# Block with attention, gated linear recurrence, output projection and squared-ReLU MLP

A Trainium2 kernel in Tile, and a series of changes to it. Each change is traced through the code, then its result is given.

The kernel normalises the input, projects it on PE with fp32 operands split into `hi` and `lo` parts (three matmuls per step), and feeds attention, a gated recurrence, an output projection and a squared-ReLU MLP. `stream` walks the jobs in `JOBS`, two 512-column blocks per job and eight `passed()` calls per block. Each call counts down the steps queued by `after`, so that weight splits, gates, transposes and loads fall between the matmuls, while `interleave` mixes first-half attention into the same stream. Tiles come from pools whose tags have fixed slots, and PSUM tiles come from `BANKS`. Tile adds the data waits, and `manual_schedule` with `ORDERED` keeps PE, Activation, DVE and SP in code order through the stream.

## The inputs

The reference program's inputs, by name, type and shape:

~~~text
x: float32 [1, 2048, 1024]
mix_norm_pre: float32 [1, 1024]
mix_norm_post: float32 [1, 1024]
mlp_norm_pre: float32 [1, 1024]
mlp_norm_post: float32 [1, 1024]
w_in: float32 [1, 1024, 2560]
conv_w: float32 [1, 4, 512]
conv_b: float32 [1, 512]
w_rgate: float32 [1, 8, 64, 64]
b_rgate: float32 [1, 512]
w_igate: float32 [1, 8, 64, 64]
b_igate: float32 [1, 512]
lru_lambda: float32 [1, 512]
w_out: float32 [1, 1024, 1024]
w_ff_in: float32 [1, 1024, 4096]
w_ff_out: float32 [1, 4096, 1024]
~~~

## The kernel

This version passes the check below. Parts that the changes do not touch are left out, as marked.

~~~python
import collections
import contextlib
import numpy as np
import concourse.bass as bass
import concourse.tile as tile
from concourse import mybir
F32 = mybir.dt.float32
F32R = mybir.dt.float32r
AF = mybir.ActivationFunctionType
ALU = mybir.AluOpType
PSUM = bass.MemoryType.PSUM
DRAM = bass.MemoryType.DRAM
P = 128
S = 2048
D = 1024
KT = D // P
TB = 512
NTB = S // TB
HD = 64
NP = 4
NQ = S // P
DFF = 4096
HT = 1024
FT = DFF // P
FC = 2
NC = 4
MR = P // NC
NBH = HT // TB
NQH = HT // P
SQ2PI = 0.7978845608028654
EPS = 1e-6
NEG = -1.0e30
def f32(ap):
    return ap.bitcast(F32)
def by_residue(ap):
    return ap.rearrange("p (c m) -> p c m", c=NC)
def in_time(ap):
    return ap.rearrange("p (m c) -> p c m", c=NC)
def split(nc, hi, lo, src, lo_eng=None):
    return (nc.scalar.copy(out=hi, in_=src),
            (lo_eng or nc.vector).tensor_tensor(out=lo, in0=src, in1=f32(hi), op=ALU.subtract))
def rsqrt_mean(nc, pool, ss, k, name, eps, e=None):
    v = e or nc.vector
    ms = pool.tile([P, k], F32, tag="rs_ms", bufs=2, name=f"ms_{name}")
    sd = pool.tile([P, k], F32, tag="rs_sd", bufs=2, name=f"sd_{name}")
    r0 = pool.tile([P, k], F32, tag="rs_r0", bufs=2, name=f"r0_{name}")
    t = pool.tile([P, k], F32, tag="rs_t", bufs=2, name=f"t_{name}")
    r = pool.tile([P, k], F32, tag="rs_r", bufs=4, name=f"r_{name}")
# ... lines 49 to 62 left out
def sumsq(nc, p, acc, src, name):
    junk = p.tile([P, src.shape[-1]], mybir.dt.bfloat16, tag="junk", bufs=1, name=f"junk_{name}")
    nc.scalar.activation(out=junk, in_=src, func=AF.Square, accum_out=acc)
class Project:
    def __init__(self, tc, p, pa, pl, bank, cst, scr, x, xT, g1, w_in):
        self.tc, self.nc, self.p, self.pa, self.bank, self.cst, self.scr = tc, tc.nc, p, pa, bank, cst, scr
        self.x, self.xT, self.w_in, self.pl, self.norm = x, xT, w_in, pl, {}
        self.h, self.bc, self.lo, self.due = [None] * NBH, [None] * NBH, tc.nc.gpsimd, []
        self.g1 = p.tile([P, KT], F32, tag="g1", name="g1_sb")
        self.g1_d = g1
    def load_w(self, hf, ct, lo_eng=None, px=None, now=False):
        nc, p = self.nc, px or self.p
        hi = p.tile([P, KT, P], F32R, tag="wH", bufs=4 if px else 2, name=f"wH{hf}_{ct}")
        lo = p.tile([P, KT, P], F32R, tag="wL", bufs=4 if px else 2, name=f"wL{hf}_{ct}")
        for half in range(2):
            k0 = half * (KT // 2)
            raw = (px or self.pa).tile([P, KT // 2, P], F32, tag="wraw", bufs=6 if px else 2, name=f"wraw{hf}_{ct}_{half}")
            nc.sync.dma_start(out=raw, in_=self.w_in[ct, :, k0:k0 + KT // 2, :])
            args = hi[:, k0:k0 + KT // 2, :], lo[:, k0:k0 + KT // 2, :], raw, lo_eng or self.lo
            if px or now:
                split(nc, *args)
            else:
                self.split_later(8 + half, *args)
        return hi, lo
    def load_start(self, ct, px):
        nc, p = self.nc, px
        hi = p.tile([P, KT, P], F32R, tag="wH", bufs=4, name=f"wH0_{ct}")
        lo = p.tile([P, KT, P], F32R, tag="wL", bufs=4, name=f"wL0_{ct}")
        raws = [p.tile([P, KT // 2, P], F32, tag="wraw", bufs=6, name=f"wraw0_{ct}_{i}") for i in range(2)]
        jobs = list(START)
        def weights(k):
            while jobs and jobs[0][0] <= k:
                _, k0, k1 = jobs.pop(0)
                raw = raws[k0 // (KT // 2)][:, k0 % (KT // 2):k0 % (KT // 2) + k1 - k0, :]
                nc.sync.dma_start(out=raw, in_=self.w_in[ct, :, k0:k1, :])
                split(nc, hi[:, k0:k1, :], lo[:, k0:k1, :], raw)
        self.load_x(0, px, weights)
        return hi, lo
    def load_norm(self, tb, px=None):
        nc, p = self.nc, self.p
        n = TB // P
        parts = 1 if px else 2
        w = D // parts
        ss = p.tile([P, 2, n], F32, tag="ss", bufs=2, name=f"ss{tb}")
        for j in range(n):
            for i in range(parts):
                if px:
                    t = px.tile([P, D], F32, tag="xn", bufs=4, name=f"xn{tb}_{j}")
                else:
                    t = self.pa.tile([P, TB], F32, tag="t512", bufs=3, name=f"xn{tb}_{j}_{i}")
                nc.sync.dma_start(out=t, in_=self.x[tb * TB + j * P:tb * TB + (j + 1) * P, i * w:(i + 1) * w])
                nc.scalar.activation(out=t, in_=t, func=AF.Square, accum_out=ss[:, i, j:j + 1])
        if parts == 2:
            nc.vector.tensor_tensor(out=ss[:, 0, :], in0=ss[:, 0, :], in1=ss[:, 1, :], op=ALU.add)
        self.norm[tb] = rsqrt_mean(nc, p, ss[:, 0, :], n, f"x{tb}", self.cst["eps"], nc.gpsimd if px else None)
    def load_x(self, tb, px=None, also=None):
        nc, p = self.nc, self.p
        cs = slice(tb * TB, (tb + 1) * TB)
        row = self.h[tb % NBH] = []
        b = tb % NBH
        raws = {}
        def load(k):
            if k < KT - SH:
                raw = p.tile([P, TB], F32, tag=f"hL{b}_{k + SH}", bufs=1, name=f"xr{tb}_{k}")
            elif px and not b:
                raw = p.tile([P, TB], F32, tag=f"hL1_{k + SH - KT}", bufs=1, name=f"xr{tb}_{k}")
            elif px:
                raw = px.tile([P, TB], F32, tag="xl", bufs=2, name=f"xr{tb}_{k}")
            else:
                raw = self.pa.tile([P, TB], F32, tag="t512", bufs=3, name=f"xr{tb}_{k}")
            nc.sync.dma_start(out=raw, in_=self.xT[k, :, cs])
            raws[k] = raw
        def upper(k):
            hi = p.tile([P, TB], F32R, tag="hH", bufs=2 * KT, name=f"hH{tb}_{k}")
            lo = p.tile([P, TB], F32R, tag=f"hL{b}_{k}", bufs=1, name=f"hL{tb}_{k}")
            nc.scalar.activation(out=hi, in_=raws[k], func=AF.Identity, scale=self.g1[:, k:k + 1])
            row.append((hi, lo))
        def lower(k):
            hi, lo = row[k]
            nc.vector.scalar_tensor_tensor(out=lo, in0=raws[k], scalar=self.g1[:, k:k + 1], in1=f32(hi),
                                           op0=ALU.mult, op1=ALU.subtract)
        for k in range(KT):
            if px:
                load(k)
                if tb == 0 and k == 0:
                    nc.sync.dma_start(out=self.g1, in_=self.g1_d)
                upper(k)
                lower(k)
                if also:
                    also(k)
            else:
                for n, fn in ((k // 2 if k < KT - SH else 6, load), (5 + k, upper), (6 + k, lower)):
                    self.after(n, lambda k=k, fn=fn: fn(k))
    def spread_norm(self, tb, px=None):
        nc, r, dg, pbc = self.nc, self.norm[tb], [], []
        bcast = self.p.tile([P, TB], F32, tag="bc", bufs=2, name=f"bc{tb}")
        def made(j):
            dg.append((px or self.pa).tile([P, P], F32, tag="dg", bufs=2 if px else 1, name=f"dg{tb}_{j}"))
            nc.vector.tensor_scalar(out=dg[j], in0=self.cst["ident"], scalar1=r[:, j:j + 1], scalar2=None, op0=ALU.mult)
        def spread(j):
            if j == 0:
                pbc.append(self.bank("X", f"pbc{tb}"))
            nc.tensor.matmul(pbc[0][:, j * P:(j + 1) * P], self.cst["ones"], dg[j], start=True, stop=True)
            if j == TB // P - 1:
                nc.scalar.copy(out=bcast, in_=pbc[0])
        for j in range(TB // P):
            if px:
                made(j)
                spread(j)
            else:
                self.after(8 + j, lambda j=j: made(j))
                self.after(9 + j, lambda j=j: spread(j))
        self.bc[tb % NBH] = bcast
    def product(self, hf, ct, w, b, tag="P"):
        hi, lo = w
        pe = self.nc.tensor
        z = self.bank(tag, f"z{hf}_{ct}_{b}")
        for k in range(KT):
            hh, hl = self.h[b][k]
            pe.matmul(z, hi[:, k, :], hh, start=(k == 0), stop=False)
            pe.matmul(z, hi[:, k, :], hl, start=False, stop=False)
            pe.matmul(z, lo[:, k, :], hh, start=False, stop=(k == KT - 1))
            yield z
    def stored(self, kind, hf, pr, b, z):
# ... lines 187 to 190 left out
        zn = self.pa.tile([P, TB], F32, tag="t512", bufs=3, name=f"zn{n}")
# ... lines 192 to 195 left out
        if kind != "v":
            zh = self.pa.tile([P, TB], F32R, tag="zh", bufs=1, name=f"zh{n}")
            zl = self.pa.tile([P, TB], F32R, tag="zl", bufs=1, name=f"zl{n}")
            dst = scr[kind][hf][pr]
            def store(a, t):
                for u in range(2):
                    nc.sync.dma_start(out=f32(dst[u, a, :, cs]), in_=f32(t[u * HD:(u + 1) * HD, :]))
# ... lines 203 to 206 left out
        def turned():
# ... lines 208 to 211 left out
            vs = self.pa.tile([P, TB // P, 2, 2, HD], F32R, tag="vst", bufs=1, name=f"vs{n}")
            self.split_later(1, vs[:, :, :, 0, :], vs[:, :, :, 1, :], ptv)
            self.after(4, lambda: nc.sync.dma_start(out=f32(scr["v"][hf][pr][cs, :].rearrange("(n p) c -> p n c", p=P)),
                                                    in_=f32(vs.rearrange("p n u a c -> p n (u a c)"))))
        self.after(6, turned)
    def after(self, n, fn):
        self.due.append([n, fn])
    def split_later(self, n, hi, lo, src, lo_eng=None):
        def lower():
            ins = (lo_eng or self.nc.vector).tensor_tensor(out=lo, in0=src, in1=f32(hi), op=ALU.subtract)
            if lo_eng is self.nc.gpsimd:
                self.cst["pool"] = ins
        self.after(n, lambda: self.nc.scalar.copy(out=hi, in_=src))
        self.after(n + 1, lower)
    def passed(self):
        for d in self.due:
            d[0] -= 1
        now = [d for d in self.due if d[0] <= 0]
        self.due = [d for d in self.due if d[0] > 0]
        for _, fn in now:
            fn()
    def stream(self, jobs, first_w, between):
        first = {"q": 0, "k": 4, "v": 8, "x": 12, "g": 16}
        jobs = [(int(t[0]), [(t[i], int(t[i + 1])) for i in range(1, len(t), 2)]) for t in jobs.split()]
        tiles = [(hf, kind, i) for hf, ts in jobs for kind, i in ts]
        loaded = {tiles.pop(0): first_w}
        def load():
            if tiles:
                hf, kind, i = tiles.pop(0)
                loaded[hf, kind, i] = self.load_w(hf, first[kind] + i)
        for hf, ts in jobs:
            for b in range(NBH):
                for kind, i in ts:
                    if b == 0:
                        load()
                    between(hf, kind, i, b)
                    for n, last in enumerate(self.product(hf, first[kind] + i, loaded[hf, kind, i], b)):
                        self.passed()
                        if n < KT - 1:
                            yield
                    if kind in "qkv":
                        self.stored(kind, hf, i, b, last)
                    elif kind == "x":
                        self.convolved(hf, i, b, last, 10)
                    else:
                        self.gated(hf, i, b, last)
                    yield
        while self.due:
            self.passed()
    def recurrent_consts(self, conv_w, conv_b, w_r, b_r, w_i, b_i, lam):
        nc, p = self.nc, self.pl
        v, s, g = nc.vector, nc.scalar, nc.gpsimd
        self.cw = p.tile([P, 4, 4], F32, tag="cw", name="cw")
        nc.gpsimd.dma_start(out=self.cw, in_=conv_w)
        vec = self.vec = {}
        for nm, a in (("cb", conv_b), ("br", b_r), ("bi", b_i), ("lam", lam)):
            vec[nm] = p.tile([P, 4], F32, tag=f"vec_{nm}", name=f"vec_{nm}")
            nc.gpsimd.dma_start(out=vec[nm], in_=a)
        self.bd = {}
        for nm, a in (("r", w_r), ("i", w_i)):
            t = self.bd[nm] = p.tile([P, 4, P], F32, tag=f"bd_{nm}", name=f"bd_{nm}")
# ... lines 273 to 275 left out
        sp = p.tile([P, 6, 4], F32, tag="sp", name="sp")
# ... lines 277 to 290 left out
        self.ncs = p.tile([P, 4], F32, tag="ncs", name="ncs")
        self.pcs = p.tile([P, 4], F32, tag="pcs", name="pcs")
# ... lines 293 to 297 left out
        self.tail = p.tile([P, 4, 3], F32, tag="tail", name="tail")
        v.memset(self.tail, 0.0)
        self.state = p.tile([P, 4], F32, tag="state", name="state")
        v.memset(self.state, 0.0)
    def begin(self, w, px):
        z = {}
        def product(k, c, b, tag):
            for z[k, c, b] in self.product(0, (12 if k == "x" else 16) + c, w[(12 if k == "x" else 16) + c], b, tag):
                self.passed()
        def followed(c, b, wait):
            self.convolved(0, c, b, z["x", c, b], wait, px)
            self.gated(0, c, b, z["g", c, b], px)
        def first():
            self.spread_norm(0, px)
            followed(0, 0, 9)
            followed(1, 0, 20)
        def second():
            self.spread_norm(1, px)
            self.convolved(0, 0, 1, z["x", 0, 1], 9, px)
        for c in range(2):
            product("x", c, 0, "B")
            product("g", c, 0, "T")
        self.after(5, first)
        product("x", 0, 1, "P")
        product("g", 0, 1, "P")
        self.after(3, second)
        product("x", 1, 1, "B")
        self.gated(0, 0, 1, z["g", 0, 1], px)
        product("g", 1, 1, "T")
        followed(1, 1, 24)
    def convolved(self, hf, c, b, zx, wait, px=None):
# ... lines 329 to 331 left out
        xr = p.tile([P, TB + 3], F32, tag="xr", bufs=1, name=f"xr{n}")
        s.copy(out=xr[:, 0:3], in_=self.tail[:, c, :])
        v.tensor_tensor(out=in_time(xr[:, 3:TB + 3]), in0=by_residue(zx), in1=by_residue(self.bc[b]), op=ALU.mult)
        xc = p.tile([P, TB], F32, tag="xc", bufs=2 if p is self.pl else 1, name=f"xc{n}")
        self.xc[c, b], self.open[hf, c, b] = xc, None
        def taps():
            s.copy(out=self.tail[:, c, :], in_=xr[:, TB:TB + 3])
            s.activation(out=xc, in_=xr[:, 3:TB + 3], func=AF.Identity, scale=self.cw[:, c, 3:4],
                         bias=self.vec["cb"][:, c:c + 1])
        def sums():
            for t in (2, 1, 0):
                v.scalar_tensor_tensor(out=xc, in0=xr[:, t:t + TB], scalar=self.cw[:, c, t:t + 1], in1=xc,
                                       op0=ALU.mult, op1=ALU.add)
# ... lines 345 to 347 left out
        else:
            self.after(1, taps)
            self.after(3, sums)
        self.after(wait, lambda: self.opened(hf, c, b, p, px))
    def opened(self, hf, c, b, p, px):
        nc, vec, xc = self.nc, self.vec, self.xc[c, b]
        v, s, pe = nc.vector, nc.scalar, nc.tensor
        n = f"{hf}_{c}_{b}"
        pr = self.bank("X", f"pr{n}")
        pe.matmul(pr, self.bd["r"][:, c, :], xc, start=True, stop=True)
        r, i, th, a2 = [p.tile([P, TB], F32, tag=t, bufs=1, name=f"{t}{n}") for t in ("lr", "li", "lt", "la")]
        def gate_r():
            s.activation(out=r, in_=pr, func=AF.Tanh, scale=0.5, bias=vec["br"][:, c:c + 1])
        def gate_i():
            pi = self.bank("O" if px else "P", f"pi{n}")
            pe.matmul(pi, self.bd["i"][:, c, :], xc, start=True, stop=True)
            acts = [
                lambda: s.activation(out=i, in_=pi, func=AF.Tanh, scale=0.5, bias=vec["bi"][:, c:c + 1]),
                lambda: s.activation(out=th, in_=r, func=AF.Tanh, scale=self.pcs[:, c:c + 1], bias=self.pcs[:, c:c + 1]),
                lambda: s.activation(out=r, in_=r, func=AF.Exp, scale=self.ncs[:, c:c + 1], bias=self.ncs[:, c:c + 1]),
                lambda: s.activation(out=a2, in_=r, func=AF.Square)]
            for fn in acts[1:] + acts[:1] if not px else acts:
                fn()
        def weight():
            v.scalar_tensor_tensor(out=th, in0=a2, scalar=1.0, in1=th, op0=ALU.add, op1=ALU.mult)
            v.scalar_tensor_tensor(out=i, in0=i, scalar=1.0, in1=xc, op0=ALU.add, op1=ALU.mult)
        def root():
            s.activation(out=th, in_=th, func=AF.Sqrt, scale=0.25)
        def state():
            v.tensor_tensor(out=i, in0=i, in1=th, op=ALU.mult)
            v.tensor_tensor_scan(out=xc, data0=r, data1=i, initial=self.state[:, c:c + 1], op0=ALU.mult, op1=ALU.add)
            v.tensor_copy(out=self.state[:, c:c + 1], in_=xc[:, TB - 1:TB])
            ends = self.open.pop((hf, c, b))
            if ends:
                ends()
        gate_r()
        for wait, fn in ((3, gate_i), (5, weight), (6, root), (8, state)):
            if px:
                fn()
            else:
                self.after(wait, fn)
    def gated(self, hf, c, b, zg, px=None):
        nc, p, xc = self.nc, px if px and c % 2 else self.pl, self.xc[c, b]
        v, s = nc.vector, nc.scalar
        n = f"{hf}_{c}_{b}"
        gr = p.tile([P, TB], F32, tag="gr", bufs=1, name=f"gr{n}")
        v.tensor_tensor(out=gr, in0=zg, in1=self.bc[b], op=ALU.mult)
        ge = p.tile([P, TB], F32, tag="ge", bufs=1, name=f"ge{n}")
        steps = [
# ... lines 397 to 399 left out
            lambda: v.scalar_tensor_tensor(out=ge, in0=ge, scalar=1.0, in1=gr, op0=ALU.add, op1=ALU.mult)]
        for wait, fn in zip((1, 2, 3, 5), steps):
            if px:
                fn()
            else:
                self.after(wait, fn)
        def ends():
            v.scalar_tensor_tensor(out=by_residue(ge), in0=by_residue(ge), scalar=0.5, in1=in_time(xc), op0=ALU.mult,
                                   op1=ALU.mult)
            nc.gpsimd.dma_start(out=scr_cols(self.scr["mix"][hf][4 + c], b), in_=ge)
# ... lines 410 to 413 left out
def scr_cols(t, b):
    return t[:, b * TB:(b + 1) * TB]
def attention(tc, p, bank, cst, scr, hf, mask_a_d, mask_b_d, pj, pw=None, px=None):
# ... lines 417 to 419 left out
    NK = (hf + 1) * HT
    NX = 2 * (hf + 1)
    mask_a = p.tile([P, 2 * P], F32, tag="mask_a", name=f"mask_a{hf}")
    nc.sync.dma_start(out=mask_a, in_=mask_a_d)
    mask_b = p.tile([P, NX * P], F32, tag="mask_b", name=f"mask_b{hf}")
    nc.sync.dma_start(out=mask_b, in_=mask_b_d[:, (4 - NX) * P:])
    def runs(t):
        return t.rearrange("p (i c n m) -> p i n c m", c=NC, n=4, m=MR)
    def transpose_split(blocks, dst_h, dst_l, name):
        t = bank("pT", f"pT{hf}_{name}")
        for i, blk in enumerate(blocks):
            pe.transpose(t[:, i * P:(i + 1) * P], blk, ident)
        split(nc, dst_h, dst_l, t[:, 0:len(blocks) * P])
    def across(t, i):
        a = t[:, (i - 1) * TB + 3 * MR:(i + 1) * TB]
        return bass.AP(a.tensor, a.offset, [list(a.ap[0]), [3 * P + MR, 2], [P, NC], [1, MR]])
    def twice(t):
        row, *rest = [list(x) for x in t.ap]
        return bass.AP(t.tensor, t.offset, [row, [0, 2], *rest])
    def probs(part, n):
        tags, bufs, n = (("thA", "tlA"), 1, n) if part == "A" else (("thB", "tlB"), 2, n)
        return [p.tile([P, (8 if hf else n) * P], F32R, tag=t, bufs=bufs, name=f"{t}{hf}") for t in tags]
    def fold(dst, o, pat, **kw):
        t = p.tile([HD, TB], F32, tag="fold", bufs=1, name="fold")
        s.copy(out=t, in_=o[HD:P, :])
        v.tensor_tensor(out=dst, in0=o[0:HD, :].rearrange(pat, **kw), in1=t.rearrange(pat, **kw), op=ALU.add)
    def softmax_rows(st, u, cols, sp, sm, parts, mask, name):
        neg = p.tile([P, len(parts)], F32, tag="neg", bufs=4, name=f"neg{name}")
# ... lines 448 to 456 left out
        def exps(parts=list(parts)):
            for j, (c0, w) in enumerate(parts):
                s.activation(out=sm[:, c0:c0 + w], in_=sm[:, c0:c0 + w], func=AF.Exp, bias=neg[:, j:j + 1],
                             accum_out=st[:, 1, u, cols[j]:cols[j] + 1])
        return exps
    def head_loads(pr, u):
        n_ = f"{hf}_{2 * pr + u}"
        qs = pw.tile([P, HT], F32R, tag="w", bufs=WB, name=f"qs{n_}") if hf else p.tile([P, HT], F32R, tag="qs", bufs=2, name=f"qs{n_}")
        if px:
            kh, kl = [px.tile([P, NK], F32R, tag="r", bufs=4, name=f"k{x}{n_}") for x in "hl"]
        else:
            kh, kl = [p.tile([P, NK], F32R, tag=f"k{x}", bufs=2, name=f"k{x}{n_}") for x in "hl"]
        vb = p.tile([P, NX * NC, P], F32R, tag="vb", bufs=1 + hf, name=f"vb{n_}")
        qa = (pw or p).tile([P, HT], F32R, tag="w" if hf else "qa", bufs=WB if hf else 1, name=f"qa{n_}")
        yield qs, kh, kl, vb, qa
        nc.sync.dma_start(out=f32(qs), in_=f32(scr["q"][hf][pr][u].rearrange("a c t -> c a t")))
        def by_runs():
            for i in range(NBH):
                v.tensor_copy(out=qa[:, i * TB:(i + 1) * TB].rearrange("p (n c m) -> p n c m", c=NC, m=MR), in_=runs(qs)[:, i])
# ... lines 476 to 486 left out
    def load_vb(pr, u, x, vb):
        nc.sync.dma_start(out=f32(vb[:, x * NQH:(x + 1) * NQH, :]),
                          in_=f32(scr["v"][x][pr].rearrange("(g p) d -> p g d", p=P)[:, :, u * P:(u + 1) * P]))
    def pair_loads(pr):
        n_ = f"{hf}_{pr}"
        st = {k: pj.tile([P, 2, 2, NQH], F32, tag=f"st{k}", bufs=2, name=f"st{k}{n_}") for k in "AB"}
        na = pj.tile([P, HT], F32, tag="na", bufs=2, name=f"na{n_}")
        nb = pj.tile([P, HT], F32, tag="nb", bufs=1 + hf, name=f"nb{n_}")
        return st, na, nb
    def values_a(pr):
        n_ = f"{hf}_{pr}"
        va = p.tile([P, NQH + hf, 2 * P], F32R, tag="va", bufs=1, name=f"va{n_}")
# ... lines 499 to 507 left out
    def units(pr):
        env = {}
        def pair_env():
            if not env:
                env["st"], env["na"], env["nb"] = pair_loads(pr)
        def head(u):
            def get(rest=True):
                pair_env()
                if u not in env:
# ... lines 517 to 526 left out
        def part_a(u, b):
# ... lines 528 to 531 left out
            def scores(b2):
# ... lines 533 to 536 left out
                sm = p.tile([P, TB], F32, tag="sm", bufs=SMB[hf], name=f"sm{n_}_{n0}")
# ... lines 538 to 555 left out
                return softmax_rows(env["st"]["A"], u, (n0, n0 + 1), sp, sm, parts, mask_a, f"{n_}_{n0}")
            def turn(b2):
                if "p" not in loc:
                    loc["p"] = probs("A", 8)
# ... lines 560 to 580 left out
        def part_b(u, c):
# ... lines 582 to 590 left out
            def scores(i):
# ... lines 592 to 594 left out
                if i == 0 or hf:
                    loc["s"] = (bank("S", f"SB{n_}_{c}_{i}"),
                                p.tile([P, TB], F32, tag="sm", bufs=SMB[hf], name=f"smB{n_}_{c}_{i}"))
# ... lines 598 to 606 left out
                if i or hf:
                    cols = [(i + 1 - len(parts) + j) * NC + c for j in range(len(parts))]
                    return softmax_rows(env["st"]["B"], u, cols, sp, sm, parts, mask_b, f"B{n_}_{c}_{i}")
            def turn(k):
                if "p" not in loc:
                    loc["p"] = probs("B", 7 if hf else 3)
# ... lines 613 to 638 left out
        def ending():
            return join(pr, env["st"], env["na"], env["nb"])
        return todo, ending, [head(u) for u in range(2)]
    def join(pr, st, na, nb):
        R = 2 * NQH
        dma = (g if hf else nc.sync).dma_start
        sas = [pj.tile([P, 4, 4, NC], F32, tag="sa", bufs=2, name=f"sa{hf}_{pr}_{k}") for k in range(2)]
        for k, sa in enumerate(sas):
            v.tensor_tensor(
                out=sa, in1=cst["sel"][:, 0:NC].unsqueeze(1).unsqueeze(1).to_broadcast([P, 4, 4, NC]), op=ALU.mult,
                in0=st["A"][:, k].rearrange("p u (i n) -> p n (u i)", n=4).unsqueeze(3).to_broadcast([P, 4, 4, NC]))
        yield
        yield
        pst = bank("o", f"pst{hf}_{pr}")
        for k, sa in enumerate(sas):
            for n in range(4):
                pe.matmul(pst[0:R, k * P + n * MR:k * P + (n + 1) * MR], sa[:, n].rearrange("p a c -> p (a c)"), cst["sel"][:, NC:],
                          start=True, stop=True)
            pe.transpose(pst[0:R, (2 + k) * P:(3 + k) * P], st["B"][:, k].rearrange("p u n -> p (u n)"), ident)
        yield
        mA, dA, mB, dB = [pst[0:R, i * P:(i + 1) * P] for i in range(4)]
        jt = (pj.tile([P, TB], F32, tag="jt", bufs=1, name=f"jt{hf}_{pr}") if hf else
              p.tile([P, 2, TB], F32, tag="co", bufs=1, name=f"jt{hf}_{pr}")[:, 0])
# ... lines 662 to 678 left out
        def weights(b):
            cc = (pw or p).tile([P, 2, TB], F32, tag="w" if hf else "co", bufs=WB if hf else 1, name=f"co{hf}_{pr}_{b}")
# ... lines 681 to 706 left out
SMB = (3, 4)
WB = 5
RB = 4
GB = 6
SB = 4
BANKS = {"P": 2, "X": 1, "B": 2, "T": 2, "O": 1}
RINGS = {"A": "PPX", "C": "TTO"}
class Shared:
    def __init__(self, pg, bank):
        self.pg, self.bank = pg, bank
    def r(self, name, shape=(P, 4, TB)):
        return self.px.tile(list(shape), F32, tag="r", bufs=RB, name=name)
    def w(self, name, shape=(P, D)):
        return self.px.tile(list(shape), F32, tag="w", bufs=WB, name=name)
    def pair(self, name, shape):
        return [self.pg.tile(list(shape), F32R, tag=f"f{x}", bufs=GB, name=f"{name}{x}") for x in "HL"]
    def s(self, name, shape, dt=F32):
        return self.pg.tile(list(shape), dt, tag="s", bufs=SB, name=name)
def split_there(nc, hi, lo, lo_eng=None):
    split(nc, hi, lo, f32(lo), lo_eng)
def load_w_out(tc, p, w_out, hf, order, cst, between, later=None):
    nc = tc.nc
    wo = {}
    for k in reversed(order):
        wo[k] = [p.tile([P, D], F32R, tag=f"wo{x}{k}", name=f"wo{x}{hf}_{k}") for x in "HL"]
    for k in order:
        hi, lo = wo[k]
        between()
        with tc.issue_after(cst["load"].ins) if hf else contextlib.nullcontext():
            nc.sync.dma_start(out=f32(lo), in_=w_out[k])
        for i in range(2):
            ds = slice(i * TB, (i + 1) * TB)
            if later:
                later(14 + 2 * i, hi[:, ds], lo[:, ds], f32(lo[:, ds]))
            else:
                split_there(nc, hi[:, ds], lo[:, ds])
    return wo
class Norm:
    def __init__(self, nc, p, name, bufs=4):
        self.nc, self.st = nc, p.tile([P, 7], F32, tag="nm", bufs=bufs, name=f"nm_{name}")
        self.first, self.second = self.st[:, 0:1], self.st[:, 1:2]
    def half(self):
        e, st = self.nc.vector, self.st
        e.tensor_scalar(out=st[:, 2:3], in0=self.first, scalar1=1.0 / D, scalar2=EPS, op0=ALU.mult, op1=ALU.add)
        e.tensor_scalar(out=st[:, 3:4], in0=st[:, 2:3], scalar1=-0.5, scalar2=None, op0=ALU.mult)
# ... lines 752 to 771 left out
class OutProj:
# ... lines 773 to 780 left out
    def product(self, t, i, mx):
        pe, order = self.nc.tensor, self.order
        o = self.sh.bank("AC"[i], f"m{self.hf}_{t}_{i}")
        ds = slice(i * TB, (i + 1) * TB)
        for k in order:
            (mh, ml), (wh, wl) = mx[k], self.wo[k]
            pe.matmul(o, mh, wh[:, ds], start=(k == order[0]), stop=False)
            pe.matmul(o, mh, wl[:, ds], start=False, stop=False)
            pe.matmul(o, ml, wh[:, ds], start=False, stop=(k == order[-1]))
        return o
    def load(self, t):
        tt = self.hf * NQH + t
        xt = self.sh.w(f"xt{tt}")
        self.nc.sync.dma_start(out=xt, in_=self.x[tt * P:(tt + 1) * P, :])
        return xt
# ... lines 796 to 823 left out
LEFT = {1: "A11", 2: "A12", 3: "S4", 4: "A22", 5: "S1", 6: "S2", 7: "S3"}
RIGHT = {1: "B11", 2: "B21", 3: "B22", 4: "T4", 5: "T1", 6: "T2", 7: "T3"}
def sums_left(e, a11, a12, a21, a22, s1, s2, s3, s4):
    e(s1, a21, a22, ALU.add)
    e(s2, s1, a11, ALU.subtract)
    e(s3, a11, a21, ALU.subtract)
    e(s4, a12, s2, ALU.subtract)
def sums_right(e, b11, b12, b21, b22):
    e(b11, b12, b11, ALU.subtract)
    e(b12, b22, b12, ALU.subtract)
    e(b22, b22, b11, ALU.subtract)
    e(b21, b21, b22, ALU.subtract)
class Factors:
    EARLY, LATE = ("B11", "B21", "T3"), ("T2", "T4", "T1", "B22")
    def __init__(self, nc, sh, hf, pH):
        self.nc, self.sh, self.hf, self.H = nc, sh, hf, {}
        R = {k: sh.r(f"h2r{hf}_{k}", (P, KH, TB)) for k in ("12", "21", "11", "22")}
        self.R = [[R["11"], R["12"]], [R["21"], R["22"]]]
        self.tiles(pH, self.EARLY)
    def tiles(self, pH, names):
        for b in names:
            self.H[b] = [pH.tile([P, KH, TB], F32R, tag=f"h{x}{b}", name=f"h{x}{b}_{self.hf}") for x in "HL"]
    def split(self, b, src, cs, e=None):
        return split(self.nc, self.H[b][0][:, :, cs], self.H[b][1][:, :, cs], src[:, :, cs], lo_eng=e)
    def columns(self, ident, t, h2):
# ... lines 849 to 870 left out
    def sums(self, e, cs):
        (b11, t3), (b21, _) = self.R
        e.tensor_tensor(out=b11[:, :, cs], in0=t3[:, :, cs], in1=b11[:, :, cs], op=ALU.add)
        e.tensor_tensor(out=b21[:, :, cs], in0=b21[:, :, cs], in1=b11[:, :, cs], op=ALU.subtract)
# ... lines 875 to 885 left out
SCR = {m: i for i, m in enumerate((1, 2, 4, 5, 6, 7, 3))}
SCR_B = {5: 0, 7: 1, 4: 2, 6: 3}
AHEAD = {0: (1, 2, 7, 6, 5, 3, 4), 1: (1, 2, 7, 6, 5, 3, 4), 2: (1, 2)}
def mlp_in(tc, sh, scr, hf, H, w1, w2, place):
    nc = tc.nc
    v, s, g, pe = nc.vector, nc.scalar, nc.gpsimd, nc.tensor
    def pair(j):
        n = f"{hf}_{j}"
        raw = []
        f = {}
        def load(f):
            if hf and j < 2:
                return None, None
            t = place[j] if f == 0 and j < 2 else sh.w(f"w1r{n}_{f}", (P, KT, P))
            nc.sync.dma_start(out=t, in_=w1[2 * j + f])
            return t[:, 0:KH], t[:, KH:KT]
        def factor(m, src):
            f[m] = sh.pair(f"f{n}_{m}", (P, KH, P))
            kept = [(scr["f"][j, m][i], f32(t).rearrange("p k t -> p (k t)")) for i, t in enumerate(f[m])] if m in AHEAD.get(j, ()) else []
# ... lines 905 to 911 left out
        def product(o, m, start):
            hi, lo = f[m]
            bh, bl = H[RIGHT[m]]
            for k in range(KH):
                pe.matmul(o, hi[:, k], bh[:, k], start=start and k == 0, stop=False, skip_group_check=True)
                pe.matmul(o, hi[:, k], bl[:, k], start=False, stop=False, skip_group_check=True)
                pe.matmul(o, lo[:, k], bh[:, k], start=False, stop=k == KH - 1, skip_group_check=True)
        def act(z, src):
            s.activation(out=z, in_=src, func=AF.Relu)
            s.activation(out=z, in_=z, func=AF.Square)
        def add(t, o):
            v.tensor_tensor(out=t, in0=o, in1=t, op=ALU.add)
# ... lines 924 to 973 left out
        A = sh.r(f"as{n}")
# ... lines 975 to 981 left out
    def w2_sums(e):
        j = todo.pop(0)
        W = sh.r(f"w2s{j}")
# ... lines 985 to 998 left out
TURNS = [(0, 0, 1, 1), (1, 1, 0, 0, 1, 1, 0, 1, 0, 0, 1, 1), (0, 0, 1, 1, 0, 0, 1, 1, 0, 1, 0, 0, 1, 1)]
def mlp_out(tc, sh, p, cst, scr, hf, w2, g4, out):
# ... lines 1001 to 1008 left out
    def factors(m, j):
        parts = load(m, j)
        for hi, lo in parts:
            split_there(nc, hi, lo)
        return [*parts[0], *parts[1]]
    def load(m, j):
        n = f"{hf}_{m}_{j}"
        at = j if hf else (m_at[m] * NJ + j) % 4
        parts = []
        for x, src in (("a", scr["a"][hf][j][:, SCR[m]]),
                       ("b", scr["w2"][j][:, plain[m]] if m in plain else scr["b"][j][:, SCR_B[m]])):
            if at < GB // 2:
                hi, lo = sh.pair(f"{x}{n}", (P, TB))
            elif at < (GB + SB // 2) // 2:
                hi, lo = [sh.s(f"{x}{n}{y}", (P, TB), F32R) for y in "HL"]
            else:
                hi, lo = [p.tile([P, TB], F32R, tag="e", bufs=4 * NJ - 2 * GB - SB, name=f"{x}{n}{y}") for y in "HL"]
            with tc.issue_after(cst["load"].ins) if "load" in cst else contextlib.nullcontext():
                cst["load"] = nc.sync.dma_start(out=f32(lo), in_=src)
            parts.append((hi, lo))
        return parts
    def product(o, t, j, fs, fresh):
        ah, al, bh, bl = fs
        ts = slice(t * P, (t + 1) * P)
        pe.matmul(o, ah[:, ts], bh, start=fresh and j == 0, stop=False, skip_group_check=True)
        pe.matmul(o, ah[:, ts], bl, start=False, stop=False, skip_group_check=True)
        pe.matmul(o, al[:, ts], bh, start=False, stop=j == NJ - 1, skip_group_check=True)
# ... lines 1036 to 1043 left out
    def gains():
        g4b.append(p.tile([P, D], F32, tag="g4b", name=f"g4b{hf}"))
        with tc.issue_after(cst["load"].ins):
            nc.sync.dma_start(out=g4b[0], in_=g4.partition_broadcast(P))
# ... lines 1048 to 1052 left out
    def finish(t):
        tt = hf * NQH + t
        ss, c, h, r = [p.tile([P, 1], F32, tag=f"ss{k}", bufs=2, name=f"ss{k}{tt}") for k in range(4)]
# ... lines 1056 to 1093 left out
    if hf == 0:
# ... lines 1095 to 1110 left out
        y += [p.tile([P, D], F32, tag=f"y{t}", name=f"y{hf}_{t}") for t in range(NQH)]
# ... lines 1112 to 1173 left out
def interleave(units, rest, begin, gaps, pause=0):
    ends = []
    def fill(n, then=None):
        for i in range(n):
            next(rest, None)
            if i == 0 and then:
                then()
        if not n and then:
            then()
        if ends and next(ends[0], True):
            ends.pop(0)
# ... lines 1185 to 1197 left out
    for k, (_, turn, values, ending) in enumerate(todo):
        ahead = list(todo[k + 1][0]) if k + 1 < len(todo) else [lambda: None] * 2
        early = k % n < 4 and loads
        if early:
            loads[0](False)
        whole = k + 1 < len(todo) and len(todo[k + 1][1]) == 1
        if pause:
            then = ahead[0]()
            if whole:
                then = ahead[1]()
            for i, t in enumerate(turn):
                fill(gaps[i])
                t()
                fill(1, then)
                then = None
                if i == 0:
                    if early:
                        loads[0](False)
                        if k % n == 3:
                            loads.pop(0)
                    if not whole:
                        then = ahead[1]()
            if then:
                fill(1, then)
        else:
            turn[0]()
            fill(gaps[0])
            fill(gaps[1], ahead[0]())
            if early:
                loads[0](False)
                if k % n == 3:
                    loads.pop(0)
# ... lines 1230 to 1238 left out
FIRSTFILL = 32
LEAD = 4
NJ = FT // 2
KH = KT // 2
ORDER2 = (1, 6, 5, 3, 2, 7, 4), (1, 2, 6, 7, 5, 4, 3)
START = ((0, 0, 2), (1, 2, 4), (3, 4, 8))
def trunk(tc, x, xT, g1, g2, g3, g4, w_in, conv_w, conv_b, w_r, b_r, w_i, b_i, lam, w_out, w1, w2,
# ... lines 1246 to 1248 left out
    def sb(name, side):
        return tc.tile_pool(name=name, bufs=1, side=side, reuse_waits="tile")
    def pp(name, side):
        return tc.tile_pool(name=name, bufs=1, side=side, space=PSUM, reuse_waits="tile")
    order = [4, 5, 6, 7, 0, 1, 2, 3]
    with (
        tc.tile_pool(name="cst", bufs=1, side="left") as c,
        tc.tile_pool(name="scr", bufs=1, space=DRAM) as d,
    ):
        cst = {}
        cst["ident"] = c.tile([P, P], F32, name="ident")
        nc.gpsimd.dma_start(out=cst["ident"], in_=ident_d)
        cst["sel"] = c.tile([P, NC + MR], F32, name="sel")
        nc.gpsimd.dma_start(out=cst["sel"], in_=sel_d)
        cst["ones"] = c.tile([P, P], F32, name="ones")
        nc.vector.memset(cst["ones"], 1.0)
        cst["eps"] = c.tile([P, 1], F32, name="eps")
        eps = c.tile([P, 1], F32, name="eps0")
        nc.vector.memset(eps, EPS)
        nc.scalar.activation(out=cst["eps"], in_=eps, func=AF.Identity)
        def halves(shape, dt, n, nm):
            return [[d.tile(shape, dt, name=f"s{nm}{hf}_{i}") for i in range(n)] for hf in range(2)]
        scr = {
# ... lines 1272 to 1275 left out
            "mix": [d.tile([KT, P, HT], F32, name=f"smix{hf}") for hf in range(2)],
            "x2": [d.tile([P, D], F32, name=f"sx2{i}") for i in range(S // P)],
            "a": [[d.tile([P, 7, TB], F32, name=f"sa{hf}_{j}") for j in range(NJ)] for hf in range(2)],
            "b": [d.tile([P, 4, TB], F32, name=f"sb{j}") for j in range(NJ)],
            "w2": [d.tile([P, 3, TB], F32, name=f"sw2{j}") for j in range(NJ)],
            "f": {(j, m): d.tile([2, P, TB], F32, name=f"sf{j}_{m}") for j in AHEAD for m in AHEAD[j]},
            "wout": [d.tile([P, D], F32, name=f"swo{k}") for k in range(KT)],
# ... lines 1283 to 1286 left out
        def bank(tag, name):
            if tag in RINGS:
                turn[tag] += 1
                tag = RINGS[tag][turn[tag] % 3 - 1]
            return banks.tile([P, TB], F32, tag=tag, bufs=BANKS[tag], name=name)
        wst = contextlib.ExitStack()
        def load_wo(hf, between, later=None):
            return load_w_out(tc, wst.enter_context(sb(f"wo{hf}", "right")), scr["wout"], hf, order, cst, between, later)
        with contextlib.ExitStack() as st:
# ... lines 1296 to 1302 left out
            px = xst.enter_context(sb("x0", "right"))
            w = {12: pj.load_start(12, px)}
            w[16] = pj.load_w(0, 16, nc.vector, px)
            w[13] = pj.load_w(0, 13, nc.vector, px)
            pj.load_norm(0, px)
            w[17] = pj.load_w(0, 17, nc.gpsimd, px)
            pj.load_x(1, px)
            pj.load_norm(1, px)
            first_w = pj.load_w(0, 0, now=True)
            with tc.manual_schedule(engines={mybir.EngineType.PE}):
                pj.begin(w, px)
            pj.load_norm(2, px)
            pj.load_norm(3, px)
            copies = [(scr["wout"][k], w_out[k]) for k in order]
            for j in range(NJ):
                copies += [(scr["w2"][j][:, 0], w2[2 * j][:, 0:TB]),
                           (scr["w2"][j][:, 1:3], w2[2 * j + 1].rearrange("p (a d) -> p a d", a=2))]
            def between(hf, kind, i, b):
                if (hf, kind, i, b) in NEWX:
                    n = NEWX[hf, kind, i, b]
                    pj.load_x(n)
                    pj.spread_norm(n)
                if copies and (hf, kind, i) not in NOCOPY:
                    with tc.issue_after(cst["pool"].ins):
                        nc.gpsimd.dma_start(out=copies[0][0], in_=copies[0][1])
                    del copies[0]
            place = {"S": ("B", "B"), "pT": ("T", "T"), "o": ("O", "T")}
            with tc.manual_schedule(engines=ORDERED):
                steps = pj.stream(JOBS, first_w, between)
                def run(n):
                    for _ in range(n):
                        next(steps, None)
                run(8 * AHEADJOBS)
                xst.close()
                with sb("at0", "right") as pa:
                    interleave(attention(tc, pa, lambda k, n: bank(place[k][0], n), cst, scr, 0, mask_a, mask_b, pa), steps,
                               24, (1, 1, 0, 3, 4, 3), 10)
                pg = per.enter_context(sb("g2", "right"))
                sh = Shared(pg, bank)
                lst.close()
                pj.lo = nc.vector
                wo = load_wo(0, lambda: run(12), pj.split_later)
                for _ in steps:
                    pass
            ready = [mix_columns(nc, sh, scr, 0, order, t) for t in range(2)]
        sh.px = per.enter_context(sb("px", "left"))
        def half(hf, wo, mx):
            with contextlib.ExitStack() as st:
                F = Factors(nc, sh, hf, st.enter_context(sb(f"hA{hf}", "left")))
                h2 = {}
                po = st.enter_context(sb(f"op{hf}", "left"))
                with contextlib.nullcontext():
                    place = [po.tile([P, 4, TB], F32, name="place1")] if hf else [
                        po.tile([P, KT, P], F32, name=f"place0_{j}") for j in range(2)]
                    op = OutProj(tc, sh, po, scr, hf, wo, order, x, g2, g3)
                    def columns(t):
                        F.columns(cst["ident"], t, h2.pop(t))
# ... lines 1360 to 1388 left out
            return end
        def run_all(steps):
            for _ in steps:
                pass
# ... lines 1393 to 1412 left out
SH = 2
JOBS = ("0q0 0k0 0v0 0x2 0g2 0q1 0k1 0v1 0q2 0k2 0v2 0x3 0q3 0g3 0k3 0v3 1x0 1q0 1g0 1k0 1x1 1v0 1g1 1x2 1g2 1x3 1g3 "
        "1q1 1k1 1v1 1q2 1k2 1v2 1q3 1k3 1v3")
NEWX = {(0, "v", 3, 1): 2, (1, "x", 0, 0): 3}
NOCOPY = (0, "q", 0), (0, "k", 0), (0, "v", 0)
AHEADJOBS = 9
ORDERED = {getattr(mybir.EngineType, e) for e in ("PE", "Activation", "DVE", "SP")}
def _by_residue(t):
    return t.reshape(NTB, P, NC, -1).transpose(0, 2, 1, 3).reshape(t.shape)
# ... lines 1422 to 1449 left out
def kernel(**inputs):
# ... lines 1451 to 1454 left out
    for i, a in enumerate(_layout(inputs)):
        a = np.ascontiguousarray(a)
        arrays[f"in_{i}_dram"] = a
        args.append(nc.dram_tensor(f"in_{i}_dram", a.shape, mybir.dt.from_np(a.dtype), kind="ExternalInput").ap())
    out = nc.dram_tensor("out_0_dram", (1, S, D), F32, kind="ExternalOutput").ap()
# ... lines 1460 to 1464 left out
~~~

## The check

Each version is built for the chip and then run in the instruction-level simulator with its race detector on. The run must end, and the outputs must be finite and agree with the reference within bounds. A version can fail by a data race (a PSUM bank conflict among them), a semaphore race, a deadlock, NaN or inf, wrong values, a read of memory that it has not written, or a refusal by the build. The simulator fills memory that was never written with NaN and refuses most reads of bytes that still belong to an earlier tile. Tile gives a tile its slot at its first write; tiles of one tag take their slots in the order in which the code first writes them, while other ready work may be reordered; a deadlock over slots is found when the kernel is built.

## Change 1, to the kernel above

~~~diff
--- before.py
+++ after.py
@@ -82,7 +82,7 @@
             if px or now:
                 split(nc, *args)
             else:
-                self.split_later(8 + half, *args)
+                self.split_later(8 + 2 * half, *args)
         return hi, lo
     def load_start(self, ct, px):
         nc, p = self.nc, px
@@ -151,7 +151,7 @@
                 if also:
                     also(k)
             else:
-                for n, fn in ((k // 2 if k < KT - SH else 6, load), (5 + k, upper), (6 + k, lower)):
+                for n, fn in ((k // 2, load), (5 + k, upper), (6 + k, lower)):
                     self.after(n, lambda k=k, fn=fn: fn(k))
     def spread_norm(self, tb, px=None):
         nc, r, dg, pbc = self.nc, self.norm[tb], [], []
@@ -170,8 +170,8 @@
                 made(j)
                 spread(j)
             else:
-                self.after(8 + j, lambda j=j: made(j))
-                self.after(9 + j, lambda j=j: spread(j))
+                self.after(4 + 3 * j, lambda j=j: made(j))
+                self.after(6 + 3 * j, lambda j=j: spread(j))
         self.bc[tb % NBH] = bcast
     def product(self, hf, ct, w, b, tag="P"):
         hi, lo = w
@@ -213,16 +213,12 @@
             self.split_later(1, vs[:, :, :, 0, :], vs[:, :, :, 1, :], ptv)
             self.after(4, lambda: nc.sync.dma_start(out=f32(scr["v"][hf][pr][cs, :].rearrange("(n p) c -> p n c", p=P)),
                                                     in_=f32(vs.rearrange("p n u a c -> p n (u a c)"))))
-        self.after(6, turned)
+        self.after(5, turned)
     def after(self, n, fn):
         self.due.append([n, fn])
     def split_later(self, n, hi, lo, src, lo_eng=None):
-        def lower():
-            ins = (lo_eng or self.nc.vector).tensor_tensor(out=lo, in0=src, in1=f32(hi), op=ALU.subtract)
-            if lo_eng is self.nc.gpsimd:
-                self.cst["pool"] = ins
         self.after(n, lambda: self.nc.scalar.copy(out=hi, in_=src))
-        self.after(n + 1, lower)
+        self.after(n + 1, lambda: (lo_eng or self.nc.vector).tensor_tensor(out=lo, in0=src, in1=f32(hi), op=ALU.subtract))
     def passed(self):
         for d in self.due:
             d[0] -= 1
@@ -359,7 +355,7 @@
         def gate_r():
             s.activation(out=r, in_=pr, func=AF.Tanh, scale=0.5, bias=vec["br"][:, c:c + 1])
         def gate_i():
-            pi = self.bank("O" if px else "P", f"pi{n}")
+            pi = self.bank("O" if px else "X", f"pi{n}")
             pe.matmul(pi, self.bd["i"][:, c, :], xc, start=True, stop=True)
             acts = [
                 lambda: s.activation(out=i, in_=pi, func=AF.Tanh, scale=0.5, bias=vec["bi"][:, c:c + 1]),
@@ -381,7 +377,7 @@
             if ends:
                 ends()
         gate_r()
-        for wait, fn in ((3, gate_i), (5, weight), (6, root), (8, state)):
+        for wait, fn in ((2, gate_i), (4, weight), (5, root), (7, state)):
             if px:
                 fn()
             else:
@@ -648,7 +644,6 @@
                 out=sa, in1=cst["sel"][:, 0:NC].unsqueeze(1).unsqueeze(1).to_broadcast([P, 4, 4, NC]), op=ALU.mult,
                 in0=st["A"][:, k].rearrange("p u (i n) -> p n (u i)", n=4).unsqueeze(3).to_broadcast([P, 4, 4, NC]))
         yield
-        yield
         pst = bank("o", f"pst{hf}_{pr}")
         for k, sa in enumerate(sas):
             for n in range(4):
@@ -737,7 +732,7 @@
         for i in range(2):
             ds = slice(i * TB, (i + 1) * TB)
             if later:
-                later(14 + 2 * i, hi[:, ds], lo[:, ds], f32(lo[:, ds]))
+                later(8 + 3 * i, hi[:, ds], lo[:, ds], f32(lo[:, ds]))
             else:
                 split_there(nc, hi[:, ds], lo[:, ds])
     return wo
@@ -1203,22 +1198,17 @@
         whole = k + 1 < len(todo) and len(todo[k + 1][1]) == 1
         if pause:
             then = ahead[0]()
-            if whole:
-                then = ahead[1]()
-            for i, t in enumerate(turn):
-                fill(gaps[i])
-                t()
-                fill(1, then)
-                then = None
-                if i == 0:
-                    if early:
-                        loads[0](False)
-                        if k % n == 3:
-                            loads.pop(0)
-                    if not whole:
-                        then = ahead[1]()
-            if then:
-                fill(1, then)
+            fill(gaps[0], ahead[1]() if whole else then)
+            turn[0]()
+            fill(gaps[1])
+            if early:
+                loads[0](False)
+                if k % n == 3:
+                    loads.pop(0)
+            then = None if whole else ahead[1]()
+            fill(gaps[2], then)
+            if len(turn) > 1:
+                turn[1]()
         else:
             turn[0]()
             fill(gaps[0])
@@ -1322,9 +1312,9 @@
                     n = NEWX[hf, kind, i, b]
                     pj.load_x(n)
                     pj.spread_norm(n)
-                if copies and (hf, kind, i) not in NOCOPY:
-                    with tc.issue_after(cst["pool"].ins):
-                        nc.gpsimd.dma_start(out=copies[0][0], in_=copies[0][1])
+                if copies and (hf or kind == "q" and i > 0 or "pool" in cst):
+                    cst["pool"] = True
+                    nc.gpsimd.dma_start(out=copies[0][0], in_=copies[0][1])
                     del copies[0]
             place = {"S": ("B", "B"), "pT": ("T", "T"), "o": ("O", "T")}
             with tc.manual_schedule(engines=ORDERED):
@@ -1336,7 +1326,7 @@
                 xst.close()
                 with sb("at0", "right") as pa:
                     interleave(attention(tc, pa, lambda k, n: bank(place[k][0], n), cst, scr, 0, mask_a, mask_b, pa), steps,
-                               24, (1, 1, 0, 3, 4, 3), 10)
+                               16, (1, 1, 1, 3, 4, 3), 10)
                 pg = per.enter_context(sb("g2", "right"))
                 sh = Shared(pg, bank)
                 lst.close()
@@ -1414,8 +1404,7 @@
 JOBS = ("0q0 0k0 0v0 0x2 0g2 0q1 0k1 0v1 0q2 0k2 0v2 0x3 0q3 0g3 0k3 0v3 1x0 1q0 1g0 1k0 1x1 1v0 1g1 1x2 1g2 1x3 1g3 "
         "1q1 1k1 1v1 1q2 1k2 1v2 1q3 1k3 1v3")
 NEWX = {(0, "v", 3, 1): 2, (1, "x", 0, 0): 3}
-NOCOPY = (0, "q", 0), (0, "k", 0), (0, "v", 0)
-AHEADJOBS = 9
+AHEADJOBS = 10
 ORDERED = {getattr(mybir.EngineType, e) for e in ("PE", "Activation", "DVE", "SP")}
 def _by_residue(t):
     return t.reshape(NTB, P, NC, -1).transpose(0, 2, 1, 3).reshape(t.shape)
~~~

The change retimes deferred steps, including `spread_norm` and the late `load_x` loads, moves `pi` to bank `X`, reshapes `interleave`'s pause path and drops `issue_after` from the copies. Two things are to be checked: whether no other `X` tile's first write falls between the first and last `spread` matmuls into `pbc`, and whether `t512`'s three slots cover the earlier `xr` loads beside `zn`.

`BANKS` gives `X` one slot. Count passes from `between` at `(0, "v", 3, 1)`. Block 0's `turned` fires at 5 and writes `ptv`, which lines left out take from bank `X`; `split_later(1, ...)` puts its Activation copy at 6 and its DVE subtract at 7. `spread(0)` fires at 6 and `made(1)` at 7. `made(1)` was queued earlier, so on DVE, kept in code order by `ORDERED`, it precedes the subtract. Outside `px`, `dg` has one slot.

So the first matmul into `pbc` waits for `X`, `X` waits for the subtract, the subtract stands behind `made(1)`, and `made(1)` waits for the `dg` slot that only `spread(0)` frees by reading `dg[0]`. The circle is closed. A second fault comes later: the next `NEWX` entry puts its own `spread(0)` at pass 14, ahead of this block's `spread(3)` at 15, with one `X`. Pass 6 is met first.

For `t512`, two `xr` loads at pass 3 join block 0's `zn`: three tiles, three slots. The build stops on `X`.

Verdict: it deadlocks.

Result: the version deadlocked.

~~~text
DeadlockException: Deadlock detected!
Tile pbc2_3249 (needed by I-3250, InstMatmult from kernel.py::165) is waiting for a slot of tag 'X' of pool 'banks' (bufs=1); all of that tag's slots are held by vt0_v3_0_3216.
If the tiles on a line above must be live at the same time, raise bufs= for their tag or give some of them another tag.
  line 1449, in kernel: with tile.TileContext(nc, schedule_with_timeline_sim=True) as tc:
~~~

## Change 2, to the kernel above

~~~diff
--- before.py
+++ after.py
@@ -82,7 +82,7 @@
             if px or now:
                 split(nc, *args)
             else:
-                self.split_later(8 + half, *args)
+                self.split_later(8 + 2 * half, *args)
         return hi, lo
     def load_start(self, ct, px):
         nc, p = self.nc, px
@@ -213,16 +213,12 @@
             self.split_later(1, vs[:, :, :, 0, :], vs[:, :, :, 1, :], ptv)
             self.after(4, lambda: nc.sync.dma_start(out=f32(scr["v"][hf][pr][cs, :].rearrange("(n p) c -> p n c", p=P)),
                                                     in_=f32(vs.rearrange("p n u a c -> p n (u a c)"))))
-        self.after(6, turned)
+        self.after(5, turned)
     def after(self, n, fn):
         self.due.append([n, fn])
     def split_later(self, n, hi, lo, src, lo_eng=None):
-        def lower():
-            ins = (lo_eng or self.nc.vector).tensor_tensor(out=lo, in0=src, in1=f32(hi), op=ALU.subtract)
-            if lo_eng is self.nc.gpsimd:
-                self.cst["pool"] = ins
         self.after(n, lambda: self.nc.scalar.copy(out=hi, in_=src))
-        self.after(n + 1, lower)
+        self.after(n + 1, lambda: (lo_eng or self.nc.vector).tensor_tensor(out=lo, in0=src, in1=f32(hi), op=ALU.subtract))
     def passed(self):
         for d in self.due:
             d[0] -= 1
@@ -239,6 +235,7 @@
             if tiles:
                 hf, kind, i = tiles.pop(0)
                 loaded[hf, kind, i] = self.load_w(hf, first[kind] + i)
+        load()
         for hf, ts in jobs:
             for b in range(NBH):
                 for kind, i in ts:
@@ -359,7 +356,7 @@
         def gate_r():
             s.activation(out=r, in_=pr, func=AF.Tanh, scale=0.5, bias=vec["br"][:, c:c + 1])
         def gate_i():
-            pi = self.bank("O" if px else "P", f"pi{n}")
+            pi = self.bank("O" if px else "X", f"pi{n}")
             pe.matmul(pi, self.bd["i"][:, c, :], xc, start=True, stop=True)
             acts = [
                 lambda: s.activation(out=i, in_=pi, func=AF.Tanh, scale=0.5, bias=vec["bi"][:, c:c + 1]),
@@ -381,7 +378,7 @@
             if ends:
                 ends()
         gate_r()
-        for wait, fn in ((3, gate_i), (5, weight), (6, root), (8, state)):
+        for wait, fn in ((2, gate_i), (4, weight), (5, root), (7, state)):
             if px:
                 fn()
             else:
@@ -648,7 +645,6 @@
                 out=sa, in1=cst["sel"][:, 0:NC].unsqueeze(1).unsqueeze(1).to_broadcast([P, 4, 4, NC]), op=ALU.mult,
                 in0=st["A"][:, k].rearrange("p u (i n) -> p n (u i)", n=4).unsqueeze(3).to_broadcast([P, 4, 4, NC]))
         yield
-        yield
         pst = bank("o", f"pst{hf}_{pr}")
         for k, sa in enumerate(sas):
             for n in range(4):
@@ -737,7 +733,7 @@
         for i in range(2):
             ds = slice(i * TB, (i + 1) * TB)
             if later:
-                later(14 + 2 * i, hi[:, ds], lo[:, ds], f32(lo[:, ds]))
+                later(8 + 3 * i, hi[:, ds], lo[:, ds], f32(lo[:, ds]))
             else:
                 split_there(nc, hi[:, ds], lo[:, ds])
     return wo
@@ -1203,22 +1199,17 @@
         whole = k + 1 < len(todo) and len(todo[k + 1][1]) == 1
         if pause:
             then = ahead[0]()
-            if whole:
-                then = ahead[1]()
-            for i, t in enumerate(turn):
-                fill(gaps[i])
-                t()
-                fill(1, then)
-                then = None
-                if i == 0:
-                    if early:
-                        loads[0](False)
-                        if k % n == 3:
-                            loads.pop(0)
-                    if not whole:
-                        then = ahead[1]()
-            if then:
-                fill(1, then)
+            fill(gaps[0], ahead[1]() if whole else then)
+            turn[0]()
+            fill(gaps[1])
+            if early:
+                loads[0](False)
+                if k % n == 3:
+                    loads.pop(0)
+            then = None if whole else ahead[1]()
+            fill(gaps[2], then)
+            if len(turn) > 1:
+                turn[1]()
         else:
             turn[0]()
             fill(gaps[0])
@@ -1322,9 +1313,9 @@
                     n = NEWX[hf, kind, i, b]
                     pj.load_x(n)
                     pj.spread_norm(n)
-                if copies and (hf, kind, i) not in NOCOPY:
-                    with tc.issue_after(cst["pool"].ins):
-                        nc.gpsimd.dma_start(out=copies[0][0], in_=copies[0][1])
+                if copies and (hf or kind == "q" and i > 0 or "pool" in cst):
+                    cst["pool"] = True
+                    nc.gpsimd.dma_start(out=copies[0][0], in_=copies[0][1])
                     del copies[0]
             place = {"S": ("B", "B"), "pT": ("T", "T"), "o": ("O", "T")}
             with tc.manual_schedule(engines=ORDERED):
@@ -1336,7 +1327,7 @@
                 xst.close()
                 with sb("at0", "right") as pa:
                     interleave(attention(tc, pa, lambda k, n: bank(place[k][0], n), cst, scr, 0, mask_a, mask_b, pa), steps,
-                               24, (1, 1, 0, 3, 4, 3), 10)
+                               16, (1, 1, 1, 3, 4, 3), 10)
                 pg = per.enter_context(sb("g2", "right"))
                 sh = Shared(pg, bank)
                 lst.close()
@@ -1414,8 +1405,7 @@
 JOBS = ("0q0 0k0 0v0 0x2 0g2 0q1 0k1 0v1 0q2 0k2 0v2 0x3 0q3 0g3 0k3 0v3 1x0 1q0 1g0 1k0 1x1 1v0 1g1 1x2 1g2 1x3 1g3 "
         "1q1 1k1 1v1 1q2 1k2 1v2 1q3 1k3 1v3")
 NEWX = {(0, "v", 3, 1): 2, (1, "x", 0, 0): 3}
-NOCOPY = (0, "q", 0), (0, "k", 0), (0, "v", 0)
-AHEADJOBS = 9
+AHEADJOBS = 10
 ORDERED = {getattr(mybir.EngineType, e) for e in ("PE", "Activation", "DVE", "SP")}
 def _by_residue(t):
     return t.reshape(NTB, P, NC, -1).transpose(0, 2, 1, 3).reshape(t.shape)
~~~

The change adds one `load()` before the job loop in `stream`, retimes deferred steps, moves `pi` to bank `X`, and reworks the pause path and copies. Two things are to be checked: whether each `wH`/`wL` split can get one of two slots without waiting on matmuls queued behind work that needs it, and whether `pi`, `pr` and `pbc` take bank `X` in an order that releases it.

Outside `px`, `wH` and `wL` have two slots each. `tiles.pop(0)` has already taken `0q0`, and the added `load()` takes `0k0`, so every job now loads the tile two jobs ahead: `0g2` loads `0k1`. A job has 16 passes. The first copy for `0k1` fires at pass 8 of `0g2`, when the two `wH` slots belong to `0g2`, read by its matmuls up to the last step before pass 16, and to `0q1`, not yet used. Activation runs in code order and stops at that copy.

`convolved` for block 1 of `0x2` queued `opened` with `wait` 10, so at pass 10 PE writes `pr` into `X` and `gate_r` joins Activation behind the copy. `gate_i` at pass 12 writes `pi` into `X`, which has one slot.

PE therefore waits at `pi` for `gate_r`; `gate_r` waits behind the copy; the copy waits for `0g2`'s slot; that slot waits for matmuls queued behind `pi` on PE. `pbc` has no part in this. The build deadlocks.

Verdict: it deadlocks.

Result: the version deadlocked.

~~~text
DeadlockException: Deadlock detected!
Tile wraw0_9_0_1357 (needed by I-1358, InstDMACopy from kernel.py::80) is waiting for a slot of tag 'wraw' of pool 'p1a' (bufs=2); all of that tag's slots are held by wraw0_5_0_1237, wraw0_5_1_1239.
Tile wH0_5_1235 (needed by I-1287, InstTensorCopy from kernel.py::220) is waiting for a slot of tag 'wH' of pool 'p1' (bufs=2); all of that tag's slots are held by wH0_18_1074, wH0_1_1152.
Tile pi0_2_1_1320 (needed by I-1321, InstMatmult from kernel.py::360) is waiting for a slot of tag 'X' of pool 'banks' (bufs=1); all of that tag's slots are held by pr0_2_1_1303.
If the tiles on a line above must be live at the same time, raise bufs= for their tag or give some of them another tag.
  line 1450, in kernel: with tile.TileContext(nc, schedule_with_timeline_sim=True) as tc:
~~~

## Change 3, to the kernel above

This one passes the check and is taken as given; a later change starts from it.

~~~diff
--- before.py
+++ after.py
@@ -82,7 +82,7 @@
             if px or now:
                 split(nc, *args)
             else:
-                self.split_later(8 + half, *args)
+                self.split_later(8 + 2 * half, *args)
         return hi, lo
     def load_start(self, ct, px):
         nc, p = self.nc, px
@@ -213,16 +213,12 @@
             self.split_later(1, vs[:, :, :, 0, :], vs[:, :, :, 1, :], ptv)
             self.after(4, lambda: nc.sync.dma_start(out=f32(scr["v"][hf][pr][cs, :].rearrange("(n p) c -> p n c", p=P)),
                                                     in_=f32(vs.rearrange("p n u a c -> p n (u a c)"))))
-        self.after(6, turned)
+        self.after(5, turned)
     def after(self, n, fn):
         self.due.append([n, fn])
     def split_later(self, n, hi, lo, src, lo_eng=None):
-        def lower():
-            ins = (lo_eng or self.nc.vector).tensor_tensor(out=lo, in0=src, in1=f32(hi), op=ALU.subtract)
-            if lo_eng is self.nc.gpsimd:
-                self.cst["pool"] = ins
         self.after(n, lambda: self.nc.scalar.copy(out=hi, in_=src))
-        self.after(n + 1, lower)
+        self.after(n + 1, lambda: (lo_eng or self.nc.vector).tensor_tensor(out=lo, in0=src, in1=f32(hi), op=ALU.subtract))
     def passed(self):
         for d in self.due:
             d[0] -= 1
@@ -359,7 +355,7 @@
         def gate_r():
             s.activation(out=r, in_=pr, func=AF.Tanh, scale=0.5, bias=vec["br"][:, c:c + 1])
         def gate_i():
-            pi = self.bank("O" if px else "P", f"pi{n}")
+            pi = self.bank("O" if px else "X", f"pi{n}")
             pe.matmul(pi, self.bd["i"][:, c, :], xc, start=True, stop=True)
             acts = [
                 lambda: s.activation(out=i, in_=pi, func=AF.Tanh, scale=0.5, bias=vec["bi"][:, c:c + 1]),
@@ -381,7 +377,7 @@
             if ends:
                 ends()
         gate_r()
-        for wait, fn in ((3, gate_i), (5, weight), (6, root), (8, state)):
+        for wait, fn in ((2, gate_i), (4, weight), (5, root), (7, state)):
             if px:
                 fn()
             else:
@@ -648,7 +644,6 @@
                 out=sa, in1=cst["sel"][:, 0:NC].unsqueeze(1).unsqueeze(1).to_broadcast([P, 4, 4, NC]), op=ALU.mult,
                 in0=st["A"][:, k].rearrange("p u (i n) -> p n (u i)", n=4).unsqueeze(3).to_broadcast([P, 4, 4, NC]))
         yield
-        yield
         pst = bank("o", f"pst{hf}_{pr}")
         for k, sa in enumerate(sas):
             for n in range(4):
@@ -737,7 +732,7 @@
         for i in range(2):
             ds = slice(i * TB, (i + 1) * TB)
             if later:
-                later(14 + 2 * i, hi[:, ds], lo[:, ds], f32(lo[:, ds]))
+                later(8 + 3 * i, hi[:, ds], lo[:, ds], f32(lo[:, ds]))
             else:
                 split_there(nc, hi[:, ds], lo[:, ds])
     return wo
@@ -1203,22 +1198,17 @@
         whole = k + 1 < len(todo) and len(todo[k + 1][1]) == 1
         if pause:
             then = ahead[0]()
-            if whole:
-                then = ahead[1]()
-            for i, t in enumerate(turn):
-                fill(gaps[i])
-                t()
-                fill(1, then)
-                then = None
-                if i == 0:
-                    if early:
-                        loads[0](False)
-                        if k % n == 3:
-                            loads.pop(0)
-                    if not whole:
-                        then = ahead[1]()
-            if then:
-                fill(1, then)
+            fill(gaps[0], ahead[1]() if whole else then)
+            turn[0]()
+            fill(gaps[1])
+            if early:
+                loads[0](False)
+                if k % n == 3:
+                    loads.pop(0)
+            then = None if whole else ahead[1]()
+            fill(gaps[2], then)
+            if len(turn) > 1:
+                turn[1]()
         else:
             turn[0]()
             fill(gaps[0])
@@ -1322,9 +1312,9 @@
                     n = NEWX[hf, kind, i, b]
                     pj.load_x(n)
                     pj.spread_norm(n)
-                if copies and (hf, kind, i) not in NOCOPY:
-                    with tc.issue_after(cst["pool"].ins):
-                        nc.gpsimd.dma_start(out=copies[0][0], in_=copies[0][1])
+                if copies and (hf or kind == "q" and i > 0 or "pool" in cst):
+                    cst["pool"] = True
+                    nc.gpsimd.dma_start(out=copies[0][0], in_=copies[0][1])
                     del copies[0]
             place = {"S": ("B", "B"), "pT": ("T", "T"), "o": ("O", "T")}
             with tc.manual_schedule(engines=ORDERED):
@@ -1336,7 +1326,7 @@
                 xst.close()
                 with sb("at0", "right") as pa:
                     interleave(attention(tc, pa, lambda k, n: bank(place[k][0], n), cst, scr, 0, mask_a, mask_b, pa), steps,
-                               24, (1, 1, 0, 3, 4, 3), 10)
+                               16, (1, 1, 1, 3, 4, 3), 10)
                 pg = per.enter_context(sb("g2", "right"))
                 sh = Shared(pg, bank)
                 lst.close()
@@ -1414,8 +1404,7 @@
 JOBS = ("0q0 0k0 0v0 0x2 0g2 0q1 0k1 0v1 0q2 0k2 0v2 0x3 0q3 0g3 0k3 0v3 1x0 1q0 1g0 1k0 1x1 1v0 1g1 1x2 1g2 1x3 1g3 "
         "1q1 1k1 1v1 1q2 1k2 1v2 1q3 1k3 1v3")
 NEWX = {(0, "v", 3, 1): 2, (1, "x", 0, 0): 3}
-NOCOPY = (0, "q", 0), (0, "k", 0), (0, "v", 0)
-AHEADJOBS = 9
+AHEADJOBS = 10
 ORDERED = {getattr(mybir.EngineType, e) for e in ("PE", "Activation", "DVE", "SP")}
 def _by_residue(t):
     return t.reshape(NTB, P, NC, -1).transpose(0, 2, 1, 3).reshape(t.shape)
~~~

## Change 4, on top of change 3

This one passes the check and is taken as given; later changes start from it.

~~~diff
--- before.py
+++ after.py
@@ -79,7 +79,7 @@
             raw = (px or self.pa).tile([P, KT // 2, P], F32, tag="wraw", bufs=6 if px else 2, name=f"wraw{hf}_{ct}_{half}")
             nc.sync.dma_start(out=raw, in_=self.w_in[ct, :, k0:k0 + KT // 2, :])
             args = hi[:, k0:k0 + KT // 2, :], lo[:, k0:k0 + KT // 2, :], raw, lo_eng or self.lo
-            if px or now:
+            if px:
                 split(nc, *args)
             else:
                 self.split_later(8 + 2 * half, *args)
@@ -151,7 +151,7 @@
                 if also:
                     also(k)
             else:
-                for n, fn in ((k // 2 if k < KT - SH else 6, load), (5 + k, upper), (6 + k, lower)):
+                for n, fn in ((k // 2, load), (5 + k, upper), (6 + k, lower)):
                     self.after(n, lambda k=k, fn=fn: fn(k))
     def spread_norm(self, tb, px=None):
         nc, r, dg, pbc = self.nc, self.norm[tb], [], []
~~~

## Change 5, on top of change 4

~~~diff
--- before.py
+++ after.py
@@ -151,7 +151,7 @@
                 if also:
                     also(k)
             else:
-                for n, fn in ((k // 2, load), (5 + k, upper), (6 + k, lower)):
+                for n, fn in ((k // 2 if k < KT - SH else 6, load), (5 + k, upper), (6 + k, lower)):
                     self.after(n, lambda k=k, fn=fn: fn(k))
     def spread_norm(self, tb, px=None):
         nc, r, dg, pbc = self.nc, self.norm[tb], [], []
~~~

The change returns the `load_x` loads for the last `SH` values of `k` from count `k // 2` to count 6, leaving all else alone. Two things are to be checked: whether each `raws[k]` is loaded before its `upper` and `lower` run, and whether those `xr` tiles get `t512` slots, shared with `zn`, without a cycle among the in-order engines.

`load_x` queues `load` for `k` 6 and 7 at count 6, `upper` at `5 + k`, which is 11 and 12, and `lower` at `6 + k`, which is 12 and 13. `passed()` runs entries as their counts reach zero, so `raws[6]` and `raws[7]` exist, with their transfers issued, five passes before the first reader. The other six loads, at `k // 2`, use tags `hL{b}_{k + SH}` and are not touched.

Count from `between` at `(0, "v", 3, 1)`. Block 0's `zn` was written before pass 1, and `turned` fires at 5. The two loads come at 6 and block 1's `zn` at 8: two `xr` and one `zn` for three `t512` slots. The second `NEWX` entry is eight passes on, so its pair loads at 14, after `lower(6)` at 12 and `lower(7)` at 13 have freed two slots. That pair is finished by 21, and the next `zn`, from `1q0`, comes at 32. Each of these slot waits points to a reader earlier in the code, so SP, Activation and DVE, all in code order, cannot form a circle.

Verdict: it passes the check.

Result: the version passed the check.
